# A change to a kernel

A Trainium2 kernel in raw Bass. Each change is traced through the code before it is run; then its result is given, and at the end why.

## The inputs

From the reference program:

~~~python
D_MODEL = 1024
BATCH = 1
SEQ = 1024
DEPTH = 2
DEC_BATCH = 8
DEC_SEQ = 16
PAST_LEN = 256
CHUNK = 64
META = 16
N_HEADS = 16
HEAD_DIM = 64
N_KV_A = 2
WINDOW = 128
WIN_CHUNKS = WINDOW // CHUNK
N_KV_B = 1
N_IDX_HEADS = 8
IDX_DIM = 64
TOPK_MAX = 256
Q_BLOCK = 128
D_FF = 2816
CONV_W = 3
NUM_BUCKETS = 32
MAX_DISTANCE = 128
EPS = 1e-6
N_A = (DEPTH + 1) // 2
N_B = DEPTH // 2
QKV_A = (N_HEADS + 2 * N_KV_A) * HEAD_DIM
QKV_B = (N_HEADS + 2 * N_KV_B) * HEAD_DIM
IN_B = QKV_B + N_IDX_HEADS * IDX_DIM + IDX_DIM + N_IDX_HEADS
SPLIT_B = (N_HEADS * HEAD_DIM, (N_HEADS + N_KV_B) * HEAD_DIM, QKV_B,
           QKV_B + N_IDX_HEADS * IDX_DIM, QKV_B + N_IDX_HEADS * IDX_DIM + IDX_DIM)
kernel_name = "hybrid_swa_sink_dsa_convffn_stream_step"
_drawn_inputs = setup_inputs
def setup_inputs(seed: int = 0) -> dict:
    key = jax.random.key(seed)
    ks = jax.random.split(key, 32)
    f32 = jnp.float32
    nbuf = min(WINDOW, PAST_LEN)
    def nrm(k, shape, scale=1.0):
        return jax.random.normal(k, shape, f32) * scale
    return {
        "x_prompt": nrm(ks[0], (BATCH, SEQ, D_MODEL)),
        "x_sample": nrm(ks[1], (DEC_BATCH, DEC_SEQ, D_MODEL)),
        "cache_meta_k_a": nrm(ks[2], (N_A, DEC_BATCH, META, N_KV_A, HEAD_DIM)),
        "cache_meta_v_a": nrm(ks[3], (N_A, DEC_BATCH, META, N_KV_A, HEAD_DIM)),
        "cache_win_k_a": nrm(ks[4], (N_A, DEC_BATCH, nbuf, N_KV_A, HEAD_DIM)),
        "cache_win_v_a": nrm(ks[5], (N_A, DEC_BATCH, nbuf, N_KV_A, HEAD_DIM)),
        "cache_meta_k_b": nrm(ks[6], (N_B, DEC_BATCH, META, N_KV_B, HEAD_DIM)),
        "cache_meta_v_b": nrm(ks[7], (N_B, DEC_BATCH, META, N_KV_B, HEAD_DIM)),
        "cache_k_b": nrm(ks[8], (N_B, DEC_BATCH, PAST_LEN, N_KV_B, HEAD_DIM)),
        "cache_v_b": nrm(ks[9], (N_B, DEC_BATCH, PAST_LEN, N_KV_B, HEAD_DIM)),
        "cache_kidx_b": nrm(ks[10], (N_B, DEC_BATCH, PAST_LEN, IDX_DIM)),
        "state_conv": nrm(ks[11], (DEPTH, DEC_BATCH, CONV_W - 1, D_FF)),
        "meta_tokens": nrm(ks[12], (META, D_MODEL)),
        "rpe_table": nrm(ks[13], (NUM_BUCKETS, N_HEADS), 0.5),
        "g_attn": 1.0 + nrm(ks[14], (DEPTH, D_MODEL), 0.01),
        "g_ffn": 1.0 + nrm(ks[15], (DEPTH, D_MODEL), 0.01),
        "g_final": 1.0 + nrm(ks[16], (D_MODEL,), 0.01),
        "w_qkv_a": nrm(ks[17], (N_A, D_MODEL, QKV_A), D_MODEL ** -0.5),
        "sinks_a": nrm(ks[18], (N_A, N_HEADS), 0.5),
        "w_o_a": nrm(ks[19], (N_A, N_HEADS * HEAD_DIM, D_MODEL), (N_HEADS * HEAD_DIM) ** -0.5),
        "w_in_b": nrm(ks[20], (N_B, D_MODEL, IN_B), D_MODEL ** -0.5),
        "w_o_b": nrm(ks[21], (N_B, N_HEADS * HEAD_DIM, D_MODEL), (N_HEADS * HEAD_DIM) ** -0.5),
        "w_gate": nrm(ks[22], (DEPTH, D_MODEL, D_FF), D_MODEL ** -0.5),
        "w_up": nrm(ks[23], (DEPTH, D_MODEL, D_FF), D_MODEL ** -0.5),
        "conv_w": nrm(ks[24], (DEPTH, CONV_W, D_FF), CONV_W ** -0.5),
        "conv_b": nrm(ks[25], (DEPTH, D_FF), 0.01),
        "w_down": nrm(ks[26], (DEPTH, D_FF, D_MODEL), D_FF ** -0.5),
    }
def setup_inputs(seed=0):
    import zlib
    import numpy as np
    out = dict(_drawn_inputs(seed))
    spreads = {}
    factors = {'g_attn': 2.943, 'g_ffn': 2.876, 'g_final': 5.714, 'sinks_a': 7.798, 'conv_b': 3.336}
    for name, (base, spread) in spreads.items():
        noise = np.random.default_rng([zlib.crc32(name.encode()), seed]).standard_normal(out[name].shape)
        drawn = base * np.exp(spread * noise) if base else spread * noise
        out[name] = __import__('jax').numpy.asarray(drawn.astype(out[name].dtype))
    for name, factor in factors.items():
        out[name] = (out[name] * factor).astype(out[name].dtype)
    return out
~~~

## The kernel

This version passes the check below. Parts that the changes do not touch are left out, as marked.

~~~python
from contextlib import ExitStack
import numpy as np
import concourse.bass as bass
from concourse import mybir
F32 = mybir.dt.float32
F32R = mybir.dt.float32r
I32 = mybir.dt.int32
ALU = mybir.AluOpType
ACT = mybir.ActivationFunctionType
P = 128
D_MODEL = 1024
SEQ = 1024
META = 16
DEC_BATCH = 8
DEC_SEQ = 16
# ... lines 16 to 18 left out
HEADS = 16
HD = 64
KV_A = 2
# ... lines 22 to 26 left out
BUCKETS = 32
EPS = 1e-6
BIG = 1e30
KT = D_MODEL // P
FT = D_FF // P
SAMPLE = DEC_BATCH * DEC_SEQ
MAIN = META + SEQ
T = MAIN + SAMPLE + 2
# ... lines 35 to 38 left out
BAND = 2 * P
FLEN = 384
# ... lines 41 to 46 left out
def shape_constants():
    sel = np.zeros((BUCKETS, FLEN), np.float32)
# ... lines 49 to 68 left out
def build(nc, a, out):
    with ExitStack() as ctx:
        def sem(name):
            return ctx.enter_context(nc.semaphore(name))
# ... lines 73 to 91 left out
        park_dram = nc.dram_tensor("residual_park", (P, KT * T), F32).ap()
# ... lines 93 to 99 left out
        convT = sb("conv_consts", [P, 2, FT, 20])
        cs = sb("conv_ctx", [P, FT, 18])
        eps = sb("eps", [P, 1])
        sinkn = sb("sink_neg", [P, HEADS])
        small = sb("small", [P, 64])
        rs_f = sb("final_scale", [P, 9])
        kth_c = sb("kth", [P, 2, 7])
# ... lines 107 to 113 stand in the diff
        for t in range(2, QT):
            sc_off[t] = off
            off += META + P * (t + 1)
        SCW = off
        hreg = region(
            FULL,
            [("h", [P, KT, T], F32)],
            [("scm", [P, SCW], F32), ("m01", [P, 416], F32), ("sc_s", [P, 288], F32),
             ("qi0", [P, T], F32), ("qi1", [P, T], F32), ("rl0", [P, 1024], F32),
# ... lines 123 to 128 left out
        h = hreg["h"]
        x12 = region(
            2 * FULL,
            [("xh", [P, KT, T], F32R), ("xl", [P, KT, T], F32R)],
# ... lines 133 to 140 left out
            [("bb", [P, HEADS, BAND], F32), ("xb", [P, 3, 1040], F32), ("comb", [P, 2, BAND], F32),
# ... lines 142 to 147 left out
        x3 = region(
            FULL,
            [("q", [P, KT, T], F32)],
            [("oh", [P, KT, T], F32R)],
            [("gu_hi", [P, 2, T], F32R), ("gu_lo", [P, 2, T], F32R), ("ctx_rows", [18, D_FF], F32)],
            [("skip_q", [P, 6, T], F32), ("qis", [P, DEC_BATCH, IDX_HEADS // 2, DEC_SEQ], F32),
             ("to_stream", [P, DEC_BATCH, P], F32), ("kit_s", [P, 2, PAST], F32), ("wi_rows", [P, DEC_BATCH], F32)],
        )
        q, OH = x3["q"], x3["oh"]
        x4 = region(
            4 * (3 * T + 1024) + 96,
            [("ga", [P, GA], F32), ("ac", [P, GA], F32), ("gb", [P, T], F32)],
# ... lines 160 to 165 stand in the diff
             ("skip1", [P, 3 * T - 1152], F32), ("to_rows", [P, DEC_BATCH, P], F32)],
        )
        def psum(name, shape, at=None):
            return (at or ctx).enter_context(nc.psum_tensor(name, shape, F32))
        with ExitStack() as st:
            far = [psum(f"ps_far{i}", [P, 1024], st) for i in range(2)]
            near = psum("ps_near", [P, 512], st)
# ... lines 173 to 180 left out
        pe_tr = sem("pe_transposed")
        tr_out = [sem("tr_out_dve"), sem("tr_out_act")]
        w_raw = [sem("w_raw_in0"), sem("w_raw_in1")]
        w_hi_done = sem("w_hi_done")
        w_split = sem("w_split")
        mm_done = sem("gemm_done")
# ... lines 187 to 206 left out
        for kind, c0, n in proj_a:
            chunks.append(w_cols(QKV_A_W, c0, n))
        C_WOA = len(chunks)
# ... lines 210 to 212 left out
        C_PB = C_FFA + 3 * FT
        C_WOB = C_PB + len(proj_b)
        C_FFB = C_WOB + KT
        chunk_src = dict(enumerate(chunks))
        for i, (kind, c0, n) in enumerate(proj_b):
# ... lines 218 to 220 left out
        J_PA = 0
        J_WOA = J_PA + len(proj_a) + 1
# ... lines 223 to 251 left out
        def cols(t):
            return slice(META + P * t, META + P * (t + 1))
        def scols(b):
            return slice(MAIN + DEC_SEQ * b, MAIN + DEC_SEQ * (b + 1))
# ... lines 256 to 259 left out
        G_LOAD = 24
        G_KV_A = G_LOAD
        G_ATT_A = G_KV_A + 4
# ... lines 263 to 305 left out
        UA = units_a()
        PLAN_A, G_END_A = plan(UA, G_ATT_A)
        NU_A = len(UA)
# ... lines 309 to 340 left out
        NS_B = 2 * (DEC_BATCH + 1)
# ... lines 342 to 364 left out
        comb_done = sem("bias_plus_mask_done")
        back = [sem(f"residual_back{i}") for i in range(KT)]
        gf_in = sem("final_gain_in")
        s_scores = sem("scores_done")
        s_far = sem("far_min_done")
        s_red = sem("row_min_done")
        s_sink = sem("sink_column_set")
# ... lines 372 to 383 left out
        pad_done = sem("attention_pad_zeroed")
        ctx_out = sem("conv_context_stores")
        mn = sb("row_min", [P, 4])
        mnf = sb("far_min", [P, 4])
        rsum = sb("row_sum", [P, 4])
        rinv = sb("row_sum_inv", [P, 4])
# ... lines 390 to 395 stand in the diff
        NORM_G = (0, 2, 1, 3, 4)
        gul_done = sem("hidden_lo_done")
        guh_done = sem("hidden_hi_done")
        conv_step = sem("conv_step")
        gel_done = sem("gelu_done")
        prod_done = sem("hidden_done")
# ... lines 402 to 404 left out
        def finish_plan(units, steps, unit0=0):
# ... lines 406 to 412 left out
        def take_probs(eng, copy, s, units, pt, who, unit0):
            n = s["n"]
            for i, (g, i0, blocks) in enumerate(s["t"]):
                if ("dve", "act")[(n + i) % 2] != who:
                    continue
                eng.wait_ge(pe_tr, g + 1)
                if n >= 3:
                    eng.wait_ge(s_pv, unit0 + n - 2)
                bank, dst = tb[g % 2], pt(n - 1)
                if blocks[0][1] < P:
                    rows = blocks[0][1]
                    ins = copy(dst[0:rows, i0 * P:(i0 + 1) * P], bank[0:rows, 0:P])
                    if len(blocks) > 1:
                        ins = copy(dst[:, (i0 + 1) * P:(i0 + len(blocks)) * P], bank[:, P:len(blocks) * P])
                else:
                    ins = copy(dst[:, i0 * P:(i0 + len(blocks)) * P], bank[:, 0:len(blocks) * P])
                ins.then_inc(tr_out[g % 2], 1)
# ... lines 430 to 438 left out
        def pre_take_a(eng, copy, g, b, n, is_dve=False):
            if is_dve != (g % 2 == 0):
                return
            eng.wait_ge(pe_tr, g + 1)
            if b >= 2:
                eng.wait_ge(s_scores, 2 * (b - 2) + 4)
            copy(x4["kts_a"][:, b % 2, :], tb[g % 2][:, 0:320]).then_inc(tr_out[g % 2], 1)
# ... lines 446 to 451 left out
        def residual(dve, j, m, i=None):
            wait_at(dve, mm_done, j + 1, 12, i)
            dve.tensor_tensor(c3(h[:, m, :]), c3(h[:, m, :]), pse(j), ALU.add).then_inc(evac[j % 2], 1)
        def ffn_act(act, copy, l, j0):
            def tile(F, u, i, jd):
# ... lines 457 to 460 left out
                if jd is not None:
                    wait_at(act, mm_done, jd, 12, i)
# ... lines 463 to 551 left out
        IX = [(hd, t) for hd in range(IDX_HEADS) for t in range(2, QT)]
# ... lines 553 to 578 left out
        def _(sp):
# ... lines 580 to 607 left out
            def store_ctx(l, g0):
                sp.wait_ge(tr_out[0], (g0 + 7) // 2)
                sp.wait_ge(tr_out[1], (g0 + 6) // 2)
                rows = x3["ctx_rows"]
# ... lines 612 to 631 left out
            for g in range(KV_A):
                for p in range(2):
                    for h2 in range(4):
                        hd = 8 * g + 2 * h2 + p
# ... lines 636 to 653 left out
            for g in range(KV_A):
                for p in range(2):
                    for h2 in range(4):
                        hd = 8 * g + 2 * h2 + p
# ... lines 658 to 760 left out
            def load_stream(b):
                s = b % 2
                if b >= 2:
                    sp.wait_ge(pe_tr, kts_group(UB, b - 2) + 1)
                for dst, src in ((hreg["sb_kc"][0:META, s, 0:HD], a["cache_meta_k_b"][0, b, :, 0]),
# ... lines 766 to 768 left out
                    sp.dma_start(dst, src).then_inc(kb_in[s], 16)
                if b >= 2:
                    sp.wait_ge(s_pv, NU_A + 2 * (b - 2) + 4)
                for dst, src in ((hreg["sb_vc"][0:META, s, :], a["cache_meta_v_b"][0, b, :, 0]),
                                 (hreg["sb_vc"][META:32, s, :], kvtok[16 * b:16 * b + 16, 8, HD:]),
                                 (hreg["sb_v"][:, s, :, :], a["cache_v_b"][0, b, :, 0].rearrange("(a p) d -> p a d", p=P))):
                    sp.dma_start(dst, src).then_inc(vb_in[s], 16)
# ... lines 776 to 781 left out
            sp.dma_start(x4["to_rows"][:], a["c_to_rows"]).then_inc(tor_in, 16)
            sp.wait_ge(mm_done, J_WOB)
            sp.dma_start(x12["bb"][:], bass.AP(
                tensor=bias_dram.tensor, offset=127, ap=[[FLEN - 1, P], [S, HEADS], [1, BAND]])).then_inc(bb_in, 16)
            for b in range(2, DEC_BATCH):
                load_stream(b)
            for c in range(C_WOB + 3, C_FFB):
                if c == C_WOB + 5:
                    sp.wait_ge(s_pv, NU_A + NU_B)
                    for m in range(KT):
                        sp.dma_start(h[:, m, :], park_dram[:, m * T:(m + 1) * T]).then_inc(back[m], 16)
                load_w(c)
            load_ffn(1, C_FFB)
            sp.wait_ge(mm_done, J_FIN - KT)
# ... lines 796 to 798 left out
            for tt in range(9):
                for g in (G_FIN + 2 * tt, G_FIN + 2 * tt + 1):
                    sp.wait_ge(tr_out[g % 2], g // 2 + 1)
                dst = out[0][0, P * tt:P * (tt + 1), :] if tt < 8 else out[1].rearrange("b t d -> (b t) d")
                sp.dma_start(dst, x12["yt"][:, tt, :]).then_inc(stores, 16)
# ... lines 804 to 806 left out
        def _(pool):
            def split(c, n=P, waits=None):
                pool.wait_ge(w_raw[c % 2], 16 * (c // 2 + 1))
                if c >= 3:
                    pool.wait_ge(mm_done, last_job(c - 3) + 1)
                pool.tensor_copy(whi[c % 3][:, :, 0:n], raw[c % 2][:, :, 0:n]).then_inc(w_hi_done, 1)
                pool.wait_ge(w_hi_done, c + 1)
                pool.tensor_tensor(wlo[c % 3][:, :, 0:n], raw[c % 2][:, :, 0:n],
                                   whi[c % 3][:, :, 0:n].bitcast(F32), ALU.subtract).then_inc(w_split, 1)
            def split_ffn(c0):
                for c in range(c0, c0 + 4):
                    split(c)
                with pool.Fori(0, FT // 2 - 1) as i:
                    for k in range(6):
                        c = c0 + 4 + k
# ... lines 822 to 825 left out
                        pool.wait_ge(mm_done, job + 1 + 12 * i)
# ... lines 827 to 830 left out
                        pool.tensor_tensor(wlo[c % 3][:], raw[c % 2][:], whi[c % 3][:].bitcast(F32),
                                           ALU.subtract).then_inc(w_split, 1)
                for c in range(c0 + 64, c0 + 66):
                    split(c)
            def stage_rows(b, base, n):
                pool.wait_ge(mm_done, J_WOB if base else J_WOA)
                for par in range(2):
                    pool.wait_ge(evac[par], ((J_WOB if base else J_WOA) - par + 1) // 2)
# ... lines 839 to 857 stand in the diff
            def scale_rows(i):
                j = J_PB + i + 1
                pool.wait_ge(evac[j % 2], j // 2 + 1)
                dst = x4["kt2"][:] if i == 5 else q[:, i - 6, :]
                pool.tensor_tensor(dst, dst, R[:], ALU.mult).then_inc(q_scaled, 1)
            for i, (kind, c0, n) in enumerate(proj_b):
                split(C_PB + i, n)
                if i - 2 >= 5:
                    scale_rows(i - 2)
            for i in range(len(proj_b) - 2, len(proj_b)):
# ... lines 868 to 881 stand in the diff
                                   mask_b(u["t"])[:, u["w"] - w:u["w"]], ALU.add).then_inc(comb_done, 1)
            for c in range(C_WOB + 3, C_FFB):
                split(c)
            split_ffn(C_FFB)
        @block.tensor
        def _(pe):
            def tr_free(g):
                if g >= 2:
                    pe.wait_ge(tr_out[g % 2], g // 2)
            def gemm(c, j, x_hi, x_lo, n=P, gate=None):
                pe.wait_ge(w_split, c + 1)
# ... lines 893 to 902 left out
                mm.then_inc(mm_done, 1)
            def square_sum(j, m):
# ... lines 905 to 908 left out
                mm.then_inc(mm_done, 1)
# ... lines 910 to 915 left out
            def ffn(c0, j0, m, gu0):
# ... lines 917 to 921 left out
                def job(c, j, i, n_it):
                    pe.wait_ge(w_split, c + 1 + 6 * i)
# ... lines 924 to 932 left out
                    mm.then_inc(mm_done, 1)
                def down(c, j, i, f_done):
                    pe.wait_ge(w_split, c + 2 + 6 * i)
# ... lines 936 to 938 left out
                    for m_ in range(KT):
# ... lines 940 to 947 left out
                        mm.then_inc(mm_done, 1)
# ... lines 949 to 964 left out
            def attention(units, steps, scores, values):
                n_units = len(units)
                for s in steps:
# ... lines 968 to 973 left out
                    if s["ot"] is not None:
# ... lines 975 to 977 left out
                        pe.transpose(tb[s["ot"] % 2][:, 0:P], scores["op"][:, pr % 2, :], ident[:]).then_inc(pe_tr, 1)
                    if 2 <= n < n_units + 2:
                        u = units[n - 2]
                        pe.wait_ge(tr_out[0], u["tr0"])
                        pe.wait_ge(tr_out[1], u["tr1"])
# ... lines 983 to 985 left out
                    for g, i0, blocks in s["t"]:
                        tr_free(g)
                        if i0 == 0:
                            pe.wait_ge(s_exp, scores["unit0"] + n)
# ... lines 990 to 992 left out
                        mm.then_inc(pe_tr, 1)
            pe.wait_ge(const_in, 16 * N_CONST)
            for g in range(20):
# ... lines 996 to 1005 left out
                mm.then_inc(pe_tr, 1)
            for l in range(2):
# ... lines 1008 to 1010 left out
                mm.then_inc(pe_tr, 1)
# ... lines 1012 to 1014 left out
            mm.then_inc(pe_tr, 1)
            tr_free(23)
            pe.matmul(tb[1][0:HEADS, 0:FLEN], x12["tab"][:], x12["bsel"][:], start=True, stop=True).then_inc(pe_tr, 1)
# ... lines 1018 to 1022 left out
            for gi in range(2):
# ... lines 1024 to 1027 left out
                mm.then_inc(pe_tr, 1)
# ... lines 1029 to 1031 left out
            pe.transpose(tb[g % 2][:, P:2 * P], x4["vf"][:, MAIN:MAIN + SAMPLE], ident[:]).then_inc(pe_tr, 1)
            g = G_KV_A + 3
            tr_free(g)
            for i, c in enumerate((cols(QT - 1), slice(MAIN, MAIN + SAMPLE), slice(0, P))):
                for kv in range(KV_A):
                    mm = pe.transpose(tb[g % 2][:, i * P + kv * HD:i * P + (kv + 1) * HD], kt_a(kv)[64:128, c], ident[64:128, 64:128])
            mm.then_inc(pe_tr, 1)
            def pre_a(b, g):
                pe.wait_ge(sa_in[b % 2], 96 * (b // 2 + 1))
                for kv in range(KV_A):
                    for src, rows, c in ((x12["sa_kc"], 32, 0), (x12["sa_k"], P, 32)):
                        v = src[0:rows, b % 2, kv * P:(kv + 1) * P]
                        mm = pe.transpose(tb[g % 2][:, kv * 160 + c:kv * 160 + c + rows], v, ident[0:rows, 0:rows])
                mm.then_inc(pe_tr, 1)
            def stream_a(n, u):
                b, g = u["b"], u["g"]
                if n >= 2:
# ... lines 1049 to 1072 stand in the diff
                if u["kind"] == "stream":
                    vc = slice(HD * u["g"], HD * (u["g"] + 1))
                    s = u["b"] % 3
                    if u["b"] >= 0:
                        pe.wait_ge(sv_in[s], 48 * (u["b"] // 3 + 1))
                    vs = ([x12["vmeta"][0:META, vc]] if u["b"] < 0 else
                          [x12["sa_vc"][0:32, s, vc], x12["sa_v"][:, s, vc]])
                    o = po[:, 0:HD]
                else:
                    t, hd = u["t"], u["h"]
                    vc = slice(HD * (hd // 8), HD * (hd // 8 + 1))
                    vs = [x12["vmeta"][0:META, vc]] + [x12["vtok"][:, i, vc] for i in range(max(t - 1, 0), t + 1)]
                    o = po[:, HD * (hd % 2):HD * (hd % 2 + 1)]
                for i, ((_, rows), v) in enumerate(zip(u["blocks"], vs)):
                    mm = pe.matmul(o, pt[0:rows, i * P:(i + 1) * P], v, start=(i == 0), stop=(i == len(vs) - 1))
                mm.then_inc(s_pv, 1)
            pe.wait_ge(kdup, 32)
            for par in range(2):
                pe.wait_ge(evac[par], (J_WOA - par + 1) // 2)
            pe.wait_ge(tr_out[0], (G_ATT_A + 1) // 2)
            pe.wait_ge(tr_out[1], G_ATT_A // 2)
# ... lines 1094 to 1096 left out
            pe.wait_ge(tr_out[0], (G_END_A + 1) // 2)
            pe.wait_ge(tr_out[1], G_END_A // 2)
# ... lines 1099 to 1106 left out
            for par in range(2):
# ... lines 1108 to 1112 left out
                mm.then_inc(pe_tr, 1)
            gemm(C_PB + 2, J_PB + 3, XH, XL)
            def index_products(n0, n1):
# ... lines 1116 to 1119 left out
                for n in range(n0, n1):
                    hd, t = IX[n]
# ... lines 1122 to 1124 left out
                    lhs = hreg[f"qi{(hd // 2) % 2}"][r, cols(t)]
# ... lines 1126 to 1135 left out
            def cached(b):
# ... lines 1137 to 1141 left out
                mm.then_inc(pe_tr, 1)
# ... lines 1143 to 1148 left out
            for b in range(DEC_BATCH):
# ... lines 1150 to 1153 left out
                pe.wait_ge(tr_out[g % 2], g // 2 + 1)
                pe.wait_ge(ix_relu, n - 1)
                for p in range(2):
                    r = slice(64 * p, 64 * p + 64)
                    lhs = x3["qis"][r, b, :, :].rearrange("p h t -> p (h t)")
# ... lines 1159 to 1168 left out
            for gi in range(3):
                g = G_KV_B + gi
                tr_free(g)
                for i in range(4 if gi < 2 else 2):
                    tt = 4 * gi + i
                    c = cols(tt) if tt < 8 else slice(MAIN, MAIN + SAMPLE) if tt == 8 else slice(0, P)
                    mm = pe.transpose(tb[g % 2][:, P * i:P * (i + 1)], x4["kt2"][:, c], ident[:])
                mm.then_inc(pe_tr, 1)
            for i in range(7, len(proj_b)):
                gemm(C_PB + i, J_PB + i + 1, XH, XL)
            def pre_b(b, g):
                pe.wait_ge(kb_in[b % 2], 64 * (b // 2 + 1))
                pe.transpose(tb[g % 2][:, 0:META], hreg["sb_kc"][0:META, b % 2, :], ident[0:META, 0:META])
                for i in range(2):
                    mm = pe.transpose(tb[g % 2][:, META + P * i:META + P * (i + 1)], hreg["sb_k"][:, b % 2, i, :], ident[:])
                mm.then_inc(pe_tr, 1)
            def stream_b(n, u):
                b, p = u["b"], u["p"]
                if n >= 2:
# ... lines 1188 to 1218 stand in the diff
                    b = u["b"]
                    if b >= 0:
                        pe.wait_ge(vb_in[b % 2], 48 * (b // 2 + 1))
                    vs = ([hreg["kvtok"][0:META, 9, HD:]] if b < 0 else
                          [hreg["sb_vc"][0:32, b % 2, :]] + [hreg["sb_v"][:, b % 2, i, :] for i in range(2)])
                    o = po[:, 0:HD]
                else:
                    hd = u["h"]
                    vs = [hreg["kvtok"][0:META, 9, HD:]] + [hreg["kvtok"][:, i, HD:] for i in range(u["t"] + 1)]
                    o = po[:, HD * (hd % 2):HD * (hd % 2 + 1)]
                for i, ((_, rows), v) in enumerate(zip(u["blocks"], vs)):
                    mm = pe.matmul(o, pt[0:rows, i * P:(i + 1) * P], v, start=(i == 0), stop=(i == len(vs) - 1))
# ... lines 1231 to 1240 left out
            pe.wait_ge(tr_out[0], (G_END_B + 1) // 2)
            pe.wait_ge(tr_out[1], G_END_B // 2)
# ... lines 1243 to 1252 left out
            mm.then_inc(mm_done, 1)
            for gi in range(18):
# ... lines 1255 to 1260 left out
                mm.then_inc(pe_tr, 1)
        def take_rows(eng, copy, g):
            eng.wait_ge(pe_tr, g + 1)
            if g < 20:
                tt, kk = divmod(g, 2)
                if tt < 9:
                    c = cols(tt) if tt < 8 else slice(MAIN, MAIN + SAMPLE)
                    src, dst = tb[g % 2][:, :].rearrange("p (k n) -> p k n", k=4), h[:, 4 * kk:4 * kk + 4, c]
                else:
                    src = tb[g % 2][:, 0:4 * META].rearrange("p (k n) -> p k n", k=4)
                    dst = h[:, 4 * kk:4 * kk + 4, 0:META]
            elif g < 22:
                src, dst = tb[g % 2][:, 0:20 * FT].rearrange("p (f n) -> p f n", f=FT), convT[:, g - 20]
            elif g == 22:
                src, dst = tb[0][:, 0:40].rearrange("p (k n) -> p k n", k=KT), gT[:]
            else:
                src, dst = tb[1][0:HEADS, 0:FLEN], x12["brow"][:]
            copy(dst, src).then_inc(tr_out[g % 2], 1)
        def take_kv_a(eng, copy, g):
            eng.wait_ge(pe_tr, g + 1)
            i = g - G_KV_A
            bank = tb[g % 2]
            if i < 2:
                ins = copy(x12["vtok"][:, 4 * i:4 * i + 4, :], bank[:, :].rearrange("p (k n) -> p k n", k=4))
            elif i == 2:
                copy(x12["vmeta"][:], bank[0:META, 0:P])
                ins = copy(rreg["vsam"][:], bank[:, P:2 * P])
            else:
                copy(x12["ktok"][:, 0:2, :], bank[:, 0:2 * P].rearrange("p (k n) -> p k n", k=2))
                ins = copy(x12["ktok"][0:META, 2, :], bank[0:META, 2 * P:3 * P])
            ins.then_inc(tr_out[g % 2], 1)
        @block.scalar
        def _(act):
            def copy(dst, src, scale=1.0):
                return act.activation(dst, src, ACT.Copy, scale=scale)
            def norm(m, j_prev, j_ss):
                if m:
                    for par in range(2):
                        act.wait_ge(evac[par], (j_prev - par + 1) // 2)
                    act.wait_ge(mm_done, j_prev)
                for k in range(KT):
                    if m < 4:
                        copy(XH[:, k, :], h[:, k, :], gT[:, k, NORM_G[m]:NORM_G[m] + 1]).then_inc(xh_done, 1)
                    dst = x4["acc"] if k == 0 else x4["sq0"] if k % 2 else x4["sq1"]
# ... lines 1305 to 1311 left out
            def attention(units, steps, x_of, w_of, op, out_lo, pt, pt_w, unit0, pair0, pre):
                nu = len(units)
                for s in steps:
# ... lines 1315 to 1317 left out
                    if s["ot"] is not None:
# ... lines 1319 to 1321 left out
                        if u["kind"] == "prompt":
                            ins = copy(OH[:, u["h"] // 2, cols(u["t"])], bank[:, 0:P])
                        else:
                            for p in range(2):
                                dst, src = stream_out(OH, u, p, bank)
                                if src is not None:
                                    ins = copy(dst, src)
# ... lines 1329 to 1337 left out
                    if 2 <= n < nu + 2 and units[n - 2]["last"]:
# ... lines 1339 to 1342 left out
                        if u["kind"] == "prompt":
                            for p in range(2):
                                i = (n - 3 + p) % 4
                                ins = copy(op[:, pr % 2, HD * p:HD * (p + 1)], po[:, HD * p:HD * (p + 1)], rinv[:, i:i + 1])
                        else:
                            i = (n - 2) % 4
                            ins = copy(op[:, pr % 2, :].rearrange("p (a d) -> p a d", a=2),
# ... lines 1350 to 1410 left out
            act.wait_ge(mm_done, J_FIN + 1)
            act.activation(rs_f[:], far[0][:, 0:9], ACT.Sqrt, bias=eps[:, 0:1], scale=1.0 / D_MODEL).then_inc(rsqrt_in, 1)
        @block.vector
        def _(dve):
# ... lines 1415 to 1433 left out
            def attention(units, steps, reduce_unit, out_lo, pt, unit0, pair0, pre):
                nu = len(units)
                for s in steps:
# ... lines 1437 to 1439 left out
                    if n < nu:
                        dve.wait_ge(s_scores, unit0 + n + 1)
                        if n >= 3:
                            dve.wait_ge(pe_tr, units[n - 3]["t_end"])
                        reduce_unit(n, units[n])
                    if 1 <= n <= nu:
                        i = (n - 1) % 4
                        dve.wait_ge(s_exp, unit0 + n)
# ... lines 1448 to 1450 left out
                    if s["ot"] is not None:
# ... lines 1452 to 1454 left out
                        if u["kind"] == "prompt":
                            c = cols(u["t"])
                            ins = dve.tensor_tensor(out_lo[:, u["h"] // 2, c], bank[:, 0:P],
                                                    OH[:, u["h"] // 2, c].bitcast(F32), ALU.subtract)
                        else:
                            for p in range(2):
                                dst, src = stream_out(out_lo, u, p, bank)
                                hi, _ = stream_out(OH, u, p, bank)
                                if src is not None:
                                    ins = dve.tensor_tensor(dst, src, hi.bitcast(F32), ALU.subtract)
                        ins.then_inc(tr_out[g % 2], 1)
                    take_probs(dve, copy, s, units, pt, "dve", unit0)
            dve.memset(ones[:], 1.0).then_inc(dve_setup, 1)
            dve.memset(h[:, :, T - 2:T], 0.0).then_inc(dve_setup, 1)
# ... lines 1469 to 1477 left out
            for i, (kind, c0, _) in enumerate(proj_a):
                j = J_PA + i + (i >= 1)
                dve.wait_ge(mm_done, j + 1)
                src = pse(j)
                if kind == "k":
                    dve.tensor_tensor(c3(x4["kt0"][0:64, :]), src[0:64], c3(R[0:64, :]), ALU.mult)
                    ins = dve.tensor_tensor(c3(x4["kt1"][64:128, :]), src[64:128], c3(R[64:128, :]), ALU.mult)
                elif kind == "v":
                    ins = dve.tensor_tensor(c3(x4["vf"][:]), src, c3(R[:]), ALU.mult)
                else:
                    ins = dve.scalar_tensor_tensor(c3(q[:, c0 // P, :]), src, -HD ** -0.5, c3(R[:]), ALU.mult, ALU.mult)
                ins.then_inc(evac[j % 2], 1)
            dve.wait_ge(mm_done, J_WOA)
# ... lines 1491 to 1496 stand in the diff
            dve.wait_ge(ca_in, 16)
            dve.memset(ca[0:64, :, META + 192:META + 256], BIG).then_inc(ca_done, 1)
            dve.memset(ca[64:128, :, META:META + 64], BIG).then_inc(ca_done, 1)
            dve.memset(OH[:, :, T - 2:T].bitcast(F32), 0.0).then_inc(pad_done, 1)
            dve.wait_ge(ca_done, 4)
            dve.wait_ge(sb_in, 16 * 32)
            def reduce_a(n, u):
                x = x12["xa"][:, n % 3, 1:1 + u["w"]]
                m = mn[:, n % 4:n % 4 + 1]
                if u["kind"] == "stream":
# ... lines 1507 to 1509 left out
                else:
                    hd = u["h"]
                    bias = ca[:, hd, 0:272] if u["t"] else ca[:, hd, 128:272]
                    sink = sinkn[:, hd:hd + 1]
                dve.tensor_tensor_reduce(x, far[n % 2][:, 0:u["w"]], bias, 1.0, sink, ALU.add, ALU.min,
# ... lines 1515 to 1523 left out
            dve.wait_ge(mm_done, J_PB + 1)
# ... lines 1525 to 1527 left out
            def take_qi(i):
                j = J_PB + 2 + i
                dve.wait_ge(mm_done, j + 1)
                dst, src = hreg[f"qi{i % 2}"], ps[j % 2]
# ... lines 1532 to 1536 left out
                dve.tensor_tensor(c3(dst[:]), pse(j), c3(R[:]), ALU.mult).then_inc(evac[j % 2], 1)
            take_qi(0)
            kitok = hreg["kitok"]
            for par in range(2):
                g = G_KI + par
                dve.wait_ge(pe_tr, g + 1)
# ... lines 1543 to 1545 left out
                dve.tensor_scalar(kitok[:, 5 * par:5 * par + n, HD:], src[:, :, HD:], wi_scale, None, ALU.mult).then_inc(tr_out[g % 2], 1)
            take_qi(1)
            def add_scores(n):
                hd, t = IX[n]
                dst = search_cols(t - 2)
# ... lines 1551 to 1553 left out
                if hd == 0:
                    dve.tensor_scalar(dst, src, w, None, ALU.mult).then_inc(ix_acc, 1)
                else:
                    dve.wait_ge(ix_acc, n - 5)
                    dve.scalar_tensor_tensor(dst, src, w, dst, ALU.mult, ALU.add).then_inc(ix_acc, 1)
            for g in (G_KI, G_KI + 1):
                dve.wait_ge(tr_out[g % 2], g // 2 + 1)
# ... lines 1561 to 1573 left out
            dve.tensor_copy(hreg["sc_s"][:, 0:272], near[:, 0:272]).then_inc(sc_done, 1)
# ... lines 1575 to 1578 left out
            def done(ins):
                ins.then_inc(srch, 1)
# ... lines 1581 to 1592 left out
            for c in range(6):
                ins = dve.memset(inadm[c], -BIG)
# ... lines 1595 to 1605 left out
            def flip(fill):
                for c in range(7):
                    x = search_cols(c)
                    ins = dve.tensor_scalar(x, x, sign[:, c:c + 1], None, ALU.mult)
                done(ins)
                for c in range(6):
                    ins = dve.memset(inadm[c], fill)
                done(ins)
            flip(-1.0)
            base, c0 = step[0], 7
# ... lines 1616 to 1649 left out
                done(dve.scalar_tensor_tensor(A, x, t1, A, ALU.is_gt, ALU.add))
                done(dve.tensor_scalar(x, A, -BIG, BIG, ALU.mult, ALU.add))
            for c in range(6):
                dve.memset(hreg["scm"][:, sc_off[c + 2]:sc_off[c + 2] + META], 0.0).then_inc(masks, 1)
            done(dve.memset(hreg["m01"][:], 0.0))
            dve.memset(hreg["m01"][0:64, 80:144], BIG)
            dve.memset(hreg["m01"][0:64, 144 + 208:416], BIG).then_inc(masks, 1)
# ... lines 1657 to 1662 stand in the diff
            def reduce_b(n, u):
                x = x12["xb"][:, n % 3, 0:u["w"]]
                m = mn[:, n % 4:n % 4 + 1]
                if u["kind"] == "stream":
                    p = u["p"]
                    bias = x4["sbias_b"][:, p, 0:288] if u["b"] >= 0 else x4["sbias_b"][:, p, 16:32]
                    dve.tensor_tensor_reduce(x, far[n % 2][:, 0:u["w"]], bias, 1.0, BIG, ALU.add, ALU.min,
# ... lines 1670 to 1672 left out
                nw = 144 if u["t"] == 0 else BAND
                dve.wait_ge(comb_done, n - NS_B + 1)
                if w > nw:
                    init = mnf[:, n % 4:n % 4 + 1]
                    dve.tensor_tensor_reduce(x[:, 0:w - nw], far[n % 2][:, 0:w - nw], mask_b(u["t"])[:, 0:w - nw],
# ... lines 1678 to 1695 left out
            for gi in range(18):
                g = G_FIN + gi
                tt, kk = divmod(gi, 2)
                dve.wait_ge(pe_tr, g + 1)
                dve.scalar_tensor_tensor(x12["yt"][:, tt, 512 * kk:512 * (kk + 1)], tb[g % 2][:], rs_f[:, tt:tt + 1],
                                         x12["gfin"][:, 512 * kk:512 * (kk + 1)], ALU.mult, ALU.mult).then_inc(tr_out[g % 2], 1)
# ... lines 1702 to 1725 left out
~~~

## The check

Each version is built for the chip and then run in the instruction-level simulator with its race detector on. The run must end, and the outputs must be finite and agree with the reference within bounds. A version can fail by a data race, a semaphore race, a deadlock, NaN or inf, wrong values, a read of memory that it has not written, or a refusal by the build. The simulator fills memory that was never written with NaN and refuses most reads of bytes that still belong to an earlier tile. The race detector takes semaphore waits and drains, with what follows from them, as order. Queue order serves between TensorE's matmuls and transposes, except in the row-tile case below; on another engine it does not order a compute instruction's write after an earlier compute instruction's read, whatever the distance. It also counts as data races, when nothing orders them, two engines on one PSUM bank and 32-partition quadrant, reads included; two matmuls from different row tiles of one tiling mode into one bank and quadrant; and two Pool instructions in which different Q7 cores both read or both write the same 16 partitions, the cores being counted from each operand's start partition. A wait on an engine's compute instruction covers its earlier compute instructions. Most reads of SBUF or PSUM bytes last written under another tensor's name are refused, padding included.

## Change 1, to the kernel above

~~~diff
--- before.py
+++ after.py
@@ -107,7 +107,7 @@
         row15 = small[:, 0:HEADS]
         FULL = KT * T * 4
         rreg = region(4 * T + 56, [("rms_scale", [P, T], F32)],
-                      [("q_rows", [P, 2, P], F32), ("opa", [P, 2, P], F32), ("opb", [P, 2, P], F32),
+                      [("q_rows", [P, 2, 2 * P], F32), ("opa", [P, 2, P], F32),
                        ("vsam", [P, P], F32)])
         R = rreg["rms_scale"]
         sc_off, off = {}, 0
@@ -160,6 +160,7 @@
             [("sq0", [P, T], F32), ("sq1", [P, T], F32), ("acc", [P, T], F32)],
             [("kt0", [P, T], F32), ("kt1", [P, T], F32), ("vf", [P, T], F32),
              ("kts_a", [P, 2, 320], F32), ("sbias_a", [P, 2, 160], F32)],
+            [("skip_k", [P, 2 * T], F32), ("qz", [P, 4, P], F32)],
             [("kit", [P, T], F32), ("kt2", [P, T], F32), ("ki_old", [P, 4, 2, P], F32),
              ("skip_pad", [P, T - 1024], F32), ("rl1", [P, 1024], F32)],
             [("kts_b", [P, 2, 288], F32), ("sbias_b", [P, 2, 288], F32),
@@ -390,6 +391,8 @@
         srow = sb("sink_rows", [P, 2, 3])
         s_srow = sem("sink_rows_done")
         s_qrows = sem("stream_queries_staged")
+        s_qz = sem("head_queries_staged")
+        s_zero = sem("staging_zeroed")
         def kt_a(g):
             return x4["kt0"] if g == 0 else x4["kt1"]
         N_CONST = 1 + 6 + 3 + 2 + 2 + 32
@@ -839,19 +842,45 @@
                 if n >= 4:
                     pool.wait_ge(s_scores, (NU_A if base else 0) + n - 2)
                 c = scols(b) if b >= 0 else slice(0, META)
-                dst = rreg["q_rows"][:, (b + 2) % 2, :].rearrange("p (k t) -> p k t", k=KT)
-                pool.tensor_copy(dst, q[:, :, c]).then_inc(s_qrows, 1)
+                rows = rreg["q_rows"][:, (b + 2) % 2, :]
+                if base:
+                    pool.wait_ge(w_split, C_WOB + 3)
+                else:
+                    pool.wait_ge(w_split, C_WOA + 3)
+                if n:
+                    pool.wait_ge(s_sink, n if not base else NU_A)
+                for p in range(2):
+                    i_rows = 2 * (b + 1) + p + (2 * (DEC_BATCH + 1) if base else 0)
+                    if i_rows:
+                        pool.wait_ge(s_qrows, i_rows)
+                    r = slice(64 * p, 64 * p + 64)
+                    if base:
+                        pool.tensor_copy(rows[r, P * p:P * (p + 1)].rearrange("p (k t) -> p k t", k=KT), q[r, :, c]).then_inc(s_qrows, 1)
+                    else:
+                        pool.tensor_copy(rows.rearrange("p (g a k t) -> p g a k t", g=KV_A, a=2, t=DEC_SEQ)[r, :, p],
+                                               q[r, :, c].rearrange("p (g k) t -> p g k t", g=KV_A)).then_inc(s_qrows, 1)
+            def stage_head(n, u, unit0):
+                hd = u["h"]
+                r = slice(64 * (hd % 2), 64 * (hd % 2) + 64)
+                pool.wait_ge(s_scores, unit0 + n - 3)
+                pool.tensor_copy(x4["qz"][r, hd % 4, :], q[r, hd // 2, cols(u["t"])]).then_inc(s_qz, 1)
             for c in range(C_WOA):
                 split(c)
             for c in range(C_WOA, C_WOA + 3):
                 split(c)
             pool.wait_ge(s_srow, 2)
+            pool.wait_ge(s_zero, 2)
             for n, u in enumerate(UA):
                 if u["kind"] == "stream" and u["g"] == 0:
                     stage_rows(u["b"], 0, n)
+                    pool.wait_ge(s_qrows, 2 * (u["b"] + 2))
                 pool.wait_ge(pe_tr, UA[n - 3]["t_end"]) if n >= 3 else pool.wait_ge(mm_done, J_WOA)
                 src = sinkn[:, u["h"]:u["h"] + 1] if u["kind"] == "prompt" else srow[:, u["g"], 2:3]
                 pool.tensor_copy(x12["xa"][:, n % 3, 0:1], src).then_inc(s_sink, 1)
+                if u["kind"] == "prompt":
+                    pool.wait_ge(s_sink, n + 1)
+                    stage_head(n, u, 0)
+                    pool.wait_ge(s_qz, n - 2 * (DEC_BATCH + 1) + 1)
             for c in range(C_WOA + 3, C_FFA):
                 split(c)
             split_ffn(C_FFA)
@@ -868,14 +897,20 @@
                 split(C_WOB + i - len(proj_b) + 2)
                 scale_rows(i)
             split(C_WOB + 2)
+            pool.wait_ge(s_zero, 4)
             for n in range(NS_B):
                 if n % 2 == 0:
                     stage_rows(UB[n]["b"], 1, n)
+            pool.wait_ge(s_qrows, 4 * (DEC_BATCH + 1))
             pool.wait_ge(bb_in, 16)
             pool.wait_ge(masks, 7)
             for n in range(NS_B, NU_B):
                 u = UB[n]
                 w = 144 if u["t"] == 0 else BAND
+                if n > NS_B:
+                    pool.wait_ge(comb_done, n - NS_B)
+                stage_head(n, u, NU_A)
+                pool.wait_ge(s_qz, NU_A - 2 * (DEC_BATCH + 1) + n - NS_B + 1)
                 if n >= NS_B + 2:
                     pool.wait_ge(s_red, NU_A + n - 1)
                 pool.tensor_tensor(x12["comb"][:, n % 2, 0:w], x12["bb"][:, u["h"], BAND - w:BAND],
@@ -1049,24 +1084,22 @@
                     pe.wait_ge(s_red, n - 1)
                 if b >= 0:
                     pe.wait_ge(tr_out[u["kts_g"] % 2], u["kts_g"] // 2 + 1)
-                pe.wait_ge(s_qrows, b + 2)
-                for p in range(2):
-                    r = slice(64 * p, 64 * p + 64)
-                    k = x4["kts_a"][r, b % 2, 160 * g:160 * (g + 1)] if b >= 0 else kt_a(g)[r, 0:META]
-                    mm = pe.matmul(far[n % 2][r, 0:u["w"]], rreg["q_rows"][r, (b + 2) % 2, 64 * g:64 * g + 64], k, start=True, stop=True)
-                mm.then_inc(s_scores, 1)
+                pe.wait_ge(s_qrows, 2 * (b + 2))
+                k = x4["kts_a"][:, b % 2, 160 * g:160 * (g + 1)] if b >= 0 else kt_a(g)[:, 0:META]
+                pe.matmul(far[n % 2][:, 0:u["w"]], rreg["q_rows"][:, (b + 2) % 2, P * g:P * (g + 1)], k,
+                          start=True, stop=True).then_inc(s_scores, 1)
             def prompt_a(n, u):
                 t, hd = u["t"], u["h"]
-                r = slice(64 * (hd % 2), 64 * (hd % 2) + 64)
                 if n >= 2:
                     pe.wait_ge(s_red, n - 1)
-                lhs, k = q[r, hd // 2, cols(t)], kt_a(hd // 8)
+                pe.wait_ge(s_qz, n - 2 * (DEC_BATCH + 1) + 1)
+                lhs, k = x4["qz"][:, hd % 4, :], kt_a(hd // 8)
                 if t == 0:
-                    mm = pe.matmul(far[n % 2][:, 0:144], lhs, k[r, 0:144], start=True, stop=True)
+                    mm = pe.matmul(far[n % 2][:, 0:144], lhs, k[:, 0:144], start=True, stop=True)
                 else:
                     c0 = META + P * (t - 1)
-                    pe.matmul(far[n % 2][:, 0:META], lhs, k[r, 0:META], start=True, stop=True)
-                    mm = pe.matmul(far[n % 2][:, META:272], lhs, k[r, c0:c0 + BAND], start=True, stop=True)
+                    pe.matmul(far[n % 2][:, 0:META], lhs, k[:, 0:META], start=True, stop=True)
+                    mm = pe.matmul(far[n % 2][:, META:272], lhs, k[:, c0:c0 + BAND], start=True, stop=True)
                 mm.then_inc(s_scores, 1)
             def values_a(n, u):
                 pt = x12["pta"][:, n % 2, :]
@@ -1188,31 +1221,30 @@
                     pe.wait_ge(s_red, NU_A + n - 1)
                 if b >= 0:
                     pe.wait_ge(tr_out[u["kts_g"] % 2], u["kts_g"] // 2 + 1)
-                pe.wait_ge(s_qrows, DEC_BATCH + 1 + b + 2)
-                r = slice(64 * p, 64 * p + 64)
-                lhs = rreg["q_rows"][r, (b + 2) % 2, :]
+                pe.wait_ge(s_qrows, 2 * (DEC_BATCH + 1 + b + 2))
+                lhs = rreg["q_rows"][:, (b + 2) % 2, P * p:P * (p + 1)]
                 x = far[n % 2]
                 if b < 0:
-                    pe.matmul(x[:, 0:META], lhs, x4["kt2"][r, 0:META], start=True, stop=True).then_inc(s_scores, 1)
+                    pe.matmul(x[:, 0:META], lhs, x4["kt2"][:, 0:META], start=True, stop=True).then_inc(s_scores, 1)
                     return
-                kts, sel, m = x4["kts_b"][r, b % 2, :], x4["to_rows"][:, b, :], hreg["sc_s"]
+                kts, sel, m = x4["kts_b"][:, b % 2, :], x4["to_rows"][:, b, :], hreg["sc_s"]
                 pe.matmul(x[:, 0:META], lhs, kts[:, 0:META], start=True, stop=True)
-                pe.matmul(x[:, 16:32], lhs, x4["kt2"][r, scols(b)], start=True, stop=False)
+                pe.matmul(x[:, 16:32], lhs, x4["kt2"][:, scols(b)], start=True, stop=False)
                 pe.matmul(x[:, 16:32], sel, m[:, PAST:PAST + DEC_SEQ], start=False, stop=True)
                 pe.matmul(x[:, 32:288], lhs, kts[:, META:META + PAST], start=True, stop=False)
                 pe.matmul(x[:, 32:288], sel, m[:, 0:PAST], start=False, stop=True).then_inc(s_scores, 1)
             def prompt_b(n, u):
                 t, hd, w = u["t"], u["h"], u["w"]
-                r = slice(64 * (hd % 2), 64 * (hd % 2) + 64)
-                lhs, k = q[r, hd // 2, cols(t)], x4["kt2"]
+                lhs, k = x4["qz"][:, hd % 4, :], x4["kt2"]
+                pe.wait_ge(s_qz, NU_A - 2 * (DEC_BATCH + 1) + n - NS_B + 1)
                 if n >= 2:
                     pe.wait_ge(s_red, NU_A + n - 1)
                 nw = 144 if t == 0 else BAND
                 for c in range(0, w - nw, 512):
                     e = min(w - nw, c + 512)
-                    pe.matmul(far[n % 2][:, c:e], lhs, k[r, c:e], start=True, stop=True)
+                    pe.matmul(far[n % 2][:, c:e], lhs, k[:, c:e], start=True, stop=True)
                 pe.wait_ge(s_red, NU_A + n)
-                pe.matmul(near[:, 0:nw], lhs, k[r, w - nw:w], start=True, stop=True).then_inc(s_scores, 1)
+                pe.matmul(near[:, 0:nw], lhs, k[:, w - nw:w], start=True, stop=True).then_inc(s_scores, 1)
             def values_b(n, u):
                 pt = pt_b(n)
                 if u["kind"] == "stream":
@@ -1491,6 +1523,11 @@
             for g in range(G_KV_A, G_ATT_A):
                 if g % 2 == 0:
                     take_kv_a(dve, copy, g)
+            dve.wait_ge(mm_done, J_WOA)
+            dve.wait_ge(tr_out[0], (G_KV_A + 3) // 2)
+            dve.wait_ge(pe_tr, G_ATT_A)
+            dve.memset(x4["qz"][:], 0.0).then_inc(s_zero, 1)
+            dve.memset(rreg["q_rows"][:], 0.0).then_inc(s_zero, 1)
             ca = x12["ca"]
             dve.memset(ca[:, :, 0:META], 0.0).then_inc(ca_done, 1)
             dve.memset(x4["sbias_a"][:, :, 0:META], 0.0).then_inc(ca_done, 1)
@@ -1657,6 +1694,8 @@
             dve.memset(x4["sbias_b"][:, :, 0:16], 0.0).then_inc(zb, 1)
             dve.memset(x4["sbias_b"][:, :, 32:160], 0.0).then_inc(zb, 1)
             dve.wait_ge(q_scaled, 1 + KT)
+            dve.memset(x4["qz"][:], 0.0).then_inc(s_zero, 1)
+            dve.memset(rreg["q_rows"][:], 0.0).then_inc(s_zero, 1)
             dve.memset(OH[:, :, T - 2:T].bitcast(F32), 0.0).then_inc(pad_done, 1)
             dve.wait_ge(zb, 2)
             dve.wait_ge(sbb_in, 16 * 32)
~~~

### Trace

1. Inventory, in diff order.
 - `rreg`: `q_rows` becomes [P,2,256], `opb` is dropped.
 - `x4`: a new layout `skip_k` + `qz` [P,4,128].
 - New semaphores `s_qz`, `s_zero`.
 - Pool: `stage_rows` copies per half, `stage_head` is new, and both attention loops gain waits.
 - PE: `stream_a`, `prompt_a`, `stream_b`, `prompt_b` contract over 128 partitions into `far`/`near`.
 - DVE: two pairs of memsets on `qz` and `q_rows`.

2. Bytes in `rreg`. Before: 1024+1024+1024+512 = 3584. After: 2048+1024+512 = 3584, under 4T+56 = 4736 with T = 1170. `vsam` stays at 3072, `opa` moves to 2048..3072. Does anything still name `opb`? The operand bindings for `op` are in left-out lines; no printed line names it. It stays a residual risk.

3. Bytes in `x4`. `skip_k` covers 0..9360 and `qz`, on the next 32-byte boundary, 9376..11424, inside 18232. In layer A this lies on `vf` (9408..14088) and on the two pad columns at the end of `kt1` (4704..9384), clear of `kt0`, `kts_a`, `sbias_a`. In layer B `kt2` ends at 9384, again with its two pad columns under `qz`, and `ki_old` holds 9408..13504; `kts_b` and `sbias_b` end at 4608, `to_rows` starts at 14048. Apart from those pad columns, which no later matmul reads, no live key buffer overlaps.

4. Is `vf` dead at the first memset? Its readers are PE transposes with g = 24..26. DVE has `wait_ge(pe_tr, G_ATT_A)`, 28, which covers g = 27 too. The DVE reads of `R` under `q_rows` precede its g=24 copy; `wait_ge(tr_out[0], 13)` is met by the thirteenth even group, g=24, and a wait on that instruction covers the earlier ones. Closed.

5. Second memset pair. Pool reads `R` in nine `scale_rows`; `wait_ge(q_scaled, 1 + KT)` is 9, all of them. The PE reads of `ki_old` belong to the index scores, whose result DVE has already copied from `near` into `sc_s`. The exact waits there are left out, but the data chain of the search runs through them. Nothing printed contradicts it.

6. Layout of the stream queries in A. View (g a k t) = 2·2·4·16 = 256. For p=0 partitions 0..63 go to a=0, for p=1 partitions 64..127 go to a=1. The lhs `P*g:P*(g+1)` has columns a·64+k·16+t. Column block a has data only on half a; the other half is zero from the memset. Output rows match the old split into `far[r]`. The keys must be finite and duplicated on both halves: the old code already read `kts_a[r]` and `kt_a(g)[r]` for both p, and PE waits `kdup` 32. Values agree.

7. Stream queries in B: `rows[r, P*p:P*(p+1)]` with k=8, lhs slice `P*p`. The zero half is again exact, since the second memset clears `q_rows` before B's staging (`s_zero` 4). The selector matmuls already contract over 128 rows. Values agree.

8. Counts of `s_qrows`. A: b=-1 gives 1,2; b=3 gives 9,10; b=7 gives 17,18. PE waits 2(b+2): 2, 10, 18. B: PE waits 2(9+b+2): 20 at b=-1, 36 at b=7; Pool's final wait is 4·9 = 36. Own waits `i_rows`: 1..17, then 18..35. All are reachable, and each is issued after its increments.

9. Slot reuse in `q_rows`. Slot (b+2)%2 was last read by b-2, units n-4 and n-3. Pool waits `s_scores` n-2, so unit n-3 is scored. Closed for both layers.

10. `qz` slots. Slot `hd % 4` fixes the parity, so the half opposite the data always stays zero. Does the reuse wait fit? `s_scores >= unit0+n-3` covers unit n-4. For heads consecutive within a tile, heads 0,4,8,12 share slot 0 at distance four and the last trip across a tile, head 12 to head 0, is also four. `units_a` and the B unit list are left out; an order of two heads over several tiles would give distance two. The printed lines show no such order.

11. Counts of `s_qz`. A's first prompt n=18 waits 1; the last waits NU_A-18. B's n=18 waits NU_A-18+1. Both Pool and PE use the same expressions. Exact.

12. Pool core mapping: a copy starting at partition 64 uses different cores from a full-width one.
 - A, n=0: `w_split, C_WOA+3` fences the splits; later `s_sink, n` fences the sink copy.
 - Between halves `s_qrows` is waited; after p=1 comes `s_qrows, 2*(b+2)`.
 - Prompt: `s_sink, n+1` before `stage_head`, `s_qz` after.
 - B: `w_split, C_WOB+3` follows `split(C_WOB + 2)`, which also completes `scale_rows` before `q` is read. Then comes `s_qrows` 36, then `comb_done, n-NS_B` (1 at n=19) before each head, and `s_qz` before `comb`.
 Every change of start partition has a completion wait, so no two Pool instructions in which different Q7 cores both read or both write the same 16 partitions stay unordered.

13. `q` shares bytes with `OH`. Could ACT overwrite `q` before Pool reads it? `OH` of a head pair follows the transpose of its values, which follows both heads' scores, which wait `s_qz`. For streams, g=0 staging reads all k of that b before any score of b. Ordered, and no `q` column is read after its `OH` write.

14. Deadlock. A: Pool at n needs `pe_tr` of unit n-3 and `s_scores` n-3; PE makes the transposes of unit n-3 at step n-2, before scores n. B: Pool at n needs unit n-4 scored, then unit n-2 reduced, which needs `comb` n-2, already produced. `s_zero` 4 needs `q_scaled` 9, issued earlier by Pool. `bb_in` and `masks` do not depend on staged prompts. No cycle.

15. PSUM: scores now use one row tile over all 128 rows; `s_red` guards stay for `far` and `near`. Pool operands are SBUF only, with three free dimensions at most.

16. Weighing: no fault follows from printed lines. The riskiest new access is Pool's rewrite of `qz[hd % 4]` against PE's read, closed by `wait_ge(s_scores, unit0 + n - 3)` for consecutive heads. Residual doubts are the hidden unit order and hidden uses of `opb`. The forecast is that the version passes.

Verdict before the run: it passes the check (chance of passing: 77 in 100).

### Result

The version passed the check.

## Why change 1 passed

A near version failed with a data race:

~~~text
RaceCondition: Serialization hazard (Pool instruction with Q7 core 4 reading SBUF partitions 64-79 then Pool instruction with Q7 core 0 reading SBUF partitions 64-79): the earlier instruction is Pool instruction #31 and engine Pool is only synchronized with Pool instructions through #30 when the current instruction issues; two Q7 cores both reading, or both writing, the same 16 SBUF partitions at the same time can corrupt data and hang the Pool engine (seen on trn2 hardware). Make the Pool engine wait for the earlier instruction's completion before it issues the current one.
Earlier instruction:
[cut]
~~~

From that version to this one (the hunks that bear on the fault; 2 others are left out):

~~~diff
--- before.py
+++ after.py
@@ -844,12 +844,20 @@
                 c = scols(b) if b >= 0 else slice(0, META)
                 rows = rreg["q_rows"][:, (b + 2) % 2, :]
+                if base:
+                    pool.wait_ge(w_split, C_WOB + 3)
+                else:
+                    pool.wait_ge(w_split, C_WOA + 3)
+                if n:
+                    pool.wait_ge(s_sink, n if not base else NU_A)
                 for p in range(2):
+                    i_rows = 2 * (b + 1) + p + (2 * (DEC_BATCH + 1) if base else 0)
+                    if i_rows:
+                        pool.wait_ge(s_qrows, i_rows)
                     r = slice(64 * p, 64 * p + 64)
                     if base:
-                        ins = pool.tensor_copy(rows[r, P * p:P * (p + 1)].rearrange("p (k t) -> p k t", k=KT), q[r, :, c])
+                        pool.tensor_copy(rows[r, P * p:P * (p + 1)].rearrange("p (k t) -> p k t", k=KT), q[r, :, c]).then_inc(s_qrows, 1)
                     else:
-                        ins = pool.tensor_copy(rows.rearrange("p (g a k t) -> p g a k t", g=KV_A, a=2, t=DEC_SEQ)[r, :, p],
-                                               q[r, :, c].rearrange("p (g k) t -> p g k t", g=KV_A))
-                ins.then_inc(s_qrows, 1)
+                        pool.tensor_copy(rows.rearrange("p (g a k t) -> p g a k t", g=KV_A, a=2, t=DEC_SEQ)[r, :, p],
+                                               q[r, :, c].rearrange("p (g k) t -> p g k t", g=KV_A)).then_inc(s_qrows, 1)
             def stage_head(n, u, unit0):
                 hd = u["h"]
@@ -866,9 +874,12 @@
                 if u["kind"] == "stream" and u["g"] == 0:
                     stage_rows(u["b"], 0, n)
+                    pool.wait_ge(s_qrows, 2 * (u["b"] + 2))
                 pool.wait_ge(pe_tr, UA[n - 3]["t_end"]) if n >= 3 else pool.wait_ge(mm_done, J_WOA)
                 src = sinkn[:, u["h"]:u["h"] + 1] if u["kind"] == "prompt" else srow[:, u["g"], 2:3]
                 pool.tensor_copy(x12["xa"][:, n % 3, 0:1], src).then_inc(s_sink, 1)
                 if u["kind"] == "prompt":
+                    pool.wait_ge(s_sink, n + 1)
                     stage_head(n, u, 0)
+                    pool.wait_ge(s_qz, n - 2 * (DEC_BATCH + 1) + 1)
             for c in range(C_WOA + 3, C_FFA):
                 split(c)
@@ -891,4 +902,5 @@
                 if n % 2 == 0:
                     stage_rows(UB[n]["b"], 1, n)
+            pool.wait_ge(s_qrows, 4 * (DEC_BATCH + 1))
             pool.wait_ge(bb_in, 16)
             pool.wait_ge(masks, 7)
@@ -896,5 +908,8 @@
                 u = UB[n]
                 w = 144 if u["t"] == 0 else BAND
+                if n > NS_B:
+                    pool.wait_ge(comb_done, n - NS_B)
                 stage_head(n, u, NU_A)
+                pool.wait_ge(s_qz, NU_A - 2 * (DEC_BATCH + 1) + n - NS_B + 1)
                 if n >= NS_B + 2:
                     pool.wait_ge(s_red, NU_A + n - 1)
~~~

The riskiest place is the Pool staging. `stage_rows` and `stage_head` copy from partition 64 on alternate turns, among full-width Pool copies that start at 0. By the settled rule, Q7 cores are counted from the operand's start partition, so partitions 64-79 belong to core 4 in a full-width copy and to core 0 in one starting at 64. The message adds that the Pool engine should be made to wait for the earlier instruction's completion.

The passing version waits `pool.wait_ge(w_split, C_WOA + 3)` before the first half copy. The near version lacks it. Its message has core 4 reading 64-79, then core 0, with Pool synchronized only through #30. That likely names the last split's `ALU.subtract` as #31, because `pool.wait_ge(w_hi_done, c + 1)` covers only the split's first copy, followed by the `p = 1` row copy. The pair is cut from the message.

The same change of start is fenced by `s_sink`, by the per-half `s_qrows` waits, by `s_qz`, and in layer B by `w_split, C_WOB + 3` and `comb_done, n - NS_B`. What the detector would say with only one of these missing is not run. PE's counts double because each half now increments `s_qrows`.

On a chip. No chip run of this version is shown, and a pass in the simulator leaves that open.

The trace in hindsight. The forecast was right. Step 12 decided it: it listed each change of start partition with its completion wait, the hazard the near version met. Step 16 ranked the `qz` slot reuse as riskiest, while the near run failed at the core mapping already closed in step 12. Recounted: `rreg` 3584 of 4736 bytes, `qz` 9376 to 11424, `s_qrows` 18 after layer A and 36 after B, slot waits covering units through n-3 and n-4. Steps 2, 5, 10 and 14 rested partly on left-out lines: uses of `opb`, readers of `ki_old`, unit order, and the step plan. The pass settles these doubts for the simulator only.

To carry over. When a change makes Pool copy from a different start partition among full-width Pool instructions, check that every switch of start after which different Q7 cores both read or both write the same 16 partitions has a wait that covers the earlier Pool instruction, or an explicit drain, including the switch from the last instruction before the new code.
